# A change to a kernel

A Trainium2 kernel in raw Bass. Each change is traced through the code before it is run; then its result is given, and at the end why.

## The inputs

From the reference program:

~~~python
D_MODEL = 1024
BATCH = 1
SEQ = 512
DEPTH = 1
N_META = 16
CHUNK = 64
N_PAD = CHUNK - N_META
GLA_HEADS = 4
GLA_DK = 128
GLA_DV = 256
GLA_KEY = GLA_HEADS * GLA_DK
GLA_VAL = GLA_HEADS * GLA_DV
GATE_RANK = 16
GATE_TAU = 16.0
SSM_WIDTH = D_MODEL
SSM_GROUP = 16
SSM_GROUPS = SSM_WIDTH // SSM_GROUP
SSM_STATE = 64
D_FF = 4 * D_MODEL
EPS = 1e-6
Q_END = GLA_KEY
K_END = Q_END + GLA_KEY
V_END = K_END + GLA_VAL
R_END = V_END + GLA_VAL
A_END = R_END + GATE_RANK
U_END = A_END + SSM_WIDTH
G1_END = U_END + D_MODEL
IN_WIDTH = G1_END + D_MODEL
N_HEADS = 8
QK_NOPE_DIM = 64
QK_ROPE_DIM = 32
V_HEAD_DIM = 64
Q_LORA_RANK = 384
KV_LORA_RANK = 256
ROPE_BASE = 10000.0
Q_BLOCK = 128
QK_DIM = QK_NOPE_DIM + QK_ROPE_DIM
ATTN_WIDTH = N_HEADS * V_HEAD_DIM
CONV_CHANNELS = 512
CONV_KERNEL = 31
N_GROUPS = 4
EXPERTS_PER_GROUP = 8
TOP_K_IN_GROUP = 2
D_EXPERT = 128
IN_COLS = Q_LORA_RANK + KV_LORA_RANK + QK_ROPE_DIM + 2 * CONV_CHANNELS + 2 * D_MODEL
def setup_inputs(seed=0):
    out = dict(first_inputs(seed))
    for name, value in second_inputs(seed + 1).items():
        if name != "x":
            out[name + "_2"] = value
    return out
def setup_inputs(seed=0):
    import zlib
    import numpy as np
    out = dict(_drawn_inputs(seed))
    spreads = {}
    factors = {'a_re': 8.0,
     'b_re': 3.301,
     'b_im': 3.365,
     'c_re': 3.314,
     'c_im': 3.359,
     'b_glu': 4.515,
     'ada_b_2': 5.447,
     'norm1_g_2': 8.0,
     'norm2_g_2': 8.0,
     'q_norm_g_2': 8.0,
     'w_uq_2': 4.716,
     'kv_norm_g_2': 8.0,
     'conv_b_2': 8.0,
     'conv_ln_g_2': 8.0,
     'conv_ln_b_2': 8.0,
     'router_group_b_2': 8.0,
     'router_expert_b_2': 8.0,
     'final_norm_g_2': 2.754}
    for name, (base, spread) in spreads.items():
        noise = np.random.default_rng([zlib.crc32(name.encode()), seed]).standard_normal(out[name].shape)
        drawn = base * np.exp(spread * noise) if base else spread * noise
        out[name] = __import__('jax').numpy.asarray(drawn.astype(out[name].dtype))
    for name, factor in factors.items():
        out[name] = (out[name] * factor).astype(out[name].dtype)
    return out
~~~

## The kernel

This version passes the check below. Parts that the changes do not touch are left out, as marked.

~~~python
from contextlib import ExitStack
import math
import numpy as np
import concourse.bass as bass
from concourse import mybir
F32 = mybir.dt.float32
I32 = mybir.dt.int32
U32 = mybir.dt.uint32
F32R = mybir.dt.float32r
BF16 = mybir.dt.bfloat16
ALU = mybir.AluOpType
ACT = mybir.ActivationFunctionType
AX = mybir.AxisListType.X
EPS = 1e-6
NT = 528
RING = 3
# ... lines 17 to 21 left out
VEC = [("g_mix_pre", 8), ("b_gate", 4), ("gla_norm_g", 8), ("b_glu", 16), ("g_mix_post", 8),
# ... lines 23 to 36 left out
PLAN = ([("k", i) for i in range(2)] + [("v", i) for i in range(4)] + [("q", i) for i in range(2)]
# ... lines 38 to 82 left out
    def sig(self, *names):
        self.n += 1
        for name in names:
            self.table[name] = (self.sem, self.n)
        return self.sem, 1
    def own(self):
        return self.sem, self.n
    def end(self, *name):
        self.table[name] = (self.sem, self.n)
    def wait_ge(self, sem, value):
        if value > self.met.get(sem.name, 0):
            self.g.wait_ge(sem, value)
            self.met[sem.name] = value
class Banks:
    def __init__(self, banks):
        self.banks, self.place = banks, {}
# ... lines 99 to 103 left out
        before = self.tenant.get(i)
# ... lines 105 to 108 left out
    def close(self, *tile):
        self.open.discard(tile)
        i = self.place[tile]
        self.order.remove(i)
        self.order.append(i)
    def at(self, *tile):
        return self.banks[self.place[tile]][:, :]
def program(nc, W, wmoe, mcst, vecs, cst, xT, wal, wgu, bc, rw, posr, posc, xslot, yslot, prep, bbar, ushuf, yshuf, kpad, out):
    ctx = ExitStack()
    with ctx:
        MUL, ADD, SUB, MAX = ALU.mult, ALU.add, ALU.subtract, ALU.max
# ... lines 120 to 122 left out
        ring_landed = [semaphore(f"ring_landed{i}") for i in range(RING)]
        slot_landed = [semaphore(f"slot_landed{i}") for i in range(RING + 3)]
# ... lines 125 to 146 left out
        def at(*name):
            if not counted:
                return values.get(name, (pe_done, 0))
            return values[name]
# ... lines 151 to 154 left out
        banks = Banks([ctx.enter_context(nc.psum_tensor(f"bank{i}", [128, 512], F32)) for i in range(8)])
        ringt = sbt("ring", [128, RING, 2048])
        wst = sbt("wsplit", [128, 2, 2, 2048], F32R)
        vt = sbt("vecs", [128, NVEC])
        ct = sbt("cst", [128, NCST])
# ... lines 160 to 162 left out
        def tile(name, at_, *dims, dt=F32):
            n = math.prod(dims)
            a = nc.alloc_sbuf_tensor_at(name, [128, n], dt, offset=base + 4 * at_)[:, :]
            if len(dims) == 2:
                a = a.rearrange("p (a b) -> p a b", b=dims[1])
            if len(dims) == 3:
                a = a.rearrange("p (a b c) -> p a b c", b=dims[1], c=dims[2])
            return a
        def vec(name):
            o, n = VOFF[name]
            return vt[:, o:o + n]
        def con(name):
            o, n = COFF[name]
# ... lines 176 to 185 stand in the diff
        alow, e1 = tile("a_low", 14528, NT), tile("exp_gate", 16208, 4, NT)
        Q, VV, VM = tile("q", 18320, 4, 512), tile("v", 20368, 4, 1024), tile("v_meta", 24464, 1024)
        U, O = tile("u", 25488, 8, 8, 66), tile("o", 29712, 8, 512)
        ex, QK = tile("decays", 14528, 3, NT), tile("qk", 16112, 4, 512)
        dc, S, SC = tile("chunk_decay", 4288, 2, 9), tile("gla_state", 33808, 8, 256), tile("gla_scores", 35856, 2, 512)
        kst, ksm = tile("k_tokens", 4312, 4, 128), tile("k_meta", 18160, 128)
        unread = tile("unread_squares", 33296, 256)
        OT = [QK[:, 2 * z:2 * z + 2, :].rearrange("p a (b d) -> p (a b) d", d=256) for z in range(2)]
        BC, EB, EA = tile("bc", 27600, 4, 512), tile("phasors", 33808, 9, 2, 32), tile("phasors8", 34384, 9, 2, 32)
# ... lines 195 to 199 left out
        TT = [tile(f"toeplitz{z}", o, 8, 128) for z, o in enumerate((19312, 20336))]
        KS, skip, own = tile("kernel_rows", 36880, 2, 240), adat[:, 0:16], adat[:, 16:32]
# ... lines 202 to 205 left out
        zgt = [tile(f"zg_row{j}", o, 512) for j, o in enumerate((2112, 2640, 3168, 1056, 3696, 1584, 23976, 24488))]
# ... lines 207 to 274 left out
        HALVES = ((0, 264), (264, NT))
# ... lines 276 to 311 left out
        def tensor(g):
            p = Tally(g, pe_done, values)
            banks.begin()
            def fresh(*tile_):
                b, before = banks.take(*tile_)
                if before:
                    p.wait_ge(*at("free", *before))
                return b
            def mm(o, l, r, first, last_):
                return g.matmul(o, l, r, start=first, stop=last_, skip_group_check=True)
            def three(o, wh, wl, xh, xl, first, last_):
                mm(o, wh, xh, first, False)
                mm(o, wh, xl, False, False)
                return mm(o, wl, xh, False, last_)
            def weights(n, nk, size):
                return [split_in(n, z)[:, 0:size].rearrange("p (k m) -> p k m", k=nk) for z in range(2)]
            def linear(name, i, cuts, nk=8, size=2048, each=None, beside=None, after=None):
                n = UNIT[name, i]
                wh, wl = weights(n, nk, size)
                per = size // nk // 128
                p.wait_ge(*at("low_part", 0) if n == 0 else at("low", n))
                if each and i == 0:
                    grown = [(j, tag, xh, xl, fresh(name, j, tag)[:, 0:xh.shape[2]]) for j in range(per) for tag, xh, xl in cuts]
                    for k in range(nk):
                        p.wait_ge(*at(each, k))
                        if n == 0 and k == 4:
                            p.wait_ge(*at("low_part", 1))
                        for j, tag, xh, xl, b in grown:
                            m = slice(128 * j, 128 * j + 128)
                            t = three(b, wh[:, k, m], wl[:, k, m], xh[:, k, :], xl[:, k, :], k == 0, k == nk - 1)
                            if k == nk - 1:
                                t.then_inc(*p.sig((name, j, tag), ("used", n)))
                        if beside and k:
                            beside(k - 1)
                    for j, tag, *_ in grown:
                        banks.close(name, j, tag)
                    if beside:
                        beside(nk - 1)
                    return
                for j in range(per):
                    m = slice(128 * j, 128 * j + 128)
                    for tag, xh, xl in cuts:
                        b = fresh(name, per * i + j, tag)[:, 0:xh.shape[2]]
                        for k in range(nk):
                            t = three(b, wh[:, k, m], wl[:, k, m], xh[:, k, :], xl[:, k, :], k == 0, k == nk - 1)
                            if k == nk - 1:
                                t.then_inc(*p.sig((name, per * i + j, tag), ("used", n)))
                            if after:
                                after(nk * j + k)
                        banks.close(name, per * i + j, tag)
            halves = [(n, xnh[:, :, lo:hi], xnl[:, :, lo:hi]) for n, (lo, hi) in enumerate(HALVES)]
            xr = [(0, xnh[:, :, 16:NT], xnl[:, :, 16:NT])]
            idle = fresh("idle")
            def keep_busy(n):
                for _ in range(n):
                    t = mm(idle[:, 0:128], ones, ident, True, True)
# ... lines 368 to 372 left out
            for m, lo in enumerate((0, 128, 256, 384, 400)):
                t = mm(b[:, m:m + 1], sq[:, 0, lo:lo + 128], ones[:, 0:1], m == 0, m == 4)
# ... lines 375 to 379 left out
            for m in range(4):
                mm(b[:, 128 * m:128 * m + 128], rt5[:, m:m + 1].to_broadcast([128, 128]), ident, True, True)
            mm(b2[:, 0:16], rt5[:, 4:5].to_broadcast([128, 128]), ident[:, 112:128], True, True).then_inc(*p.sig(("ms", "scale")))
            banks.close("ms", "scale")
# ... lines 384 to 398 stand in the diff
                b = [fresh("kt", cb, e) for e in range(2)]
                for q in range(4):
                    for k in range(2):
                        for e in range(2):
                            r, o = slice(64 * e, 64 * e + 64), 512 * k + 64 * cb + 16 * q
                            t = mm(b[e][32 * q:32 * q + 32, 0:128], BCf[r, o:o + 32], WO[cb % 2][r, k, 144 * q:144 * q + 128], k == 0, k == 1)
# ... lines 405 to 407 left out
                banks.close("kt", cb, 1)
            for half in range(2):
                for kg in range(2):
# ... lines 411 to 420 stand in the diff
                        t.then_inc(*p.sig(("v", half, m), ("used", n)))
                        if kg:
                            banks.close("v", half, m)
                    if half == 1:
                        kernels(kg)
                if half == 0:
                    p.wait_ge(*at("a_low"))
                    p.wait_ge(wgu_landed, 16)
# ... lines 429 to 435 stand in the diff
                linear("q", i, xr)
                kernels(2 + i)
            linear("u", 0, halves)
            kernels(4)
            def turn_o(h):
                p.wait_ge(*at("o_scaled", h))
                for dv in range(2):
                    b = fresh("ot", h, dv)
                    for m in range(4):
                        t = g.transpose(b[:, 128 * m:128 * m + 128], OT[h % 2][:, m, 128 * dv:128 * dv + 128], ident)
                    t.then_inc(*p.sig(("ot", h, dv)))
                    banks.close("ot", h, dv)
            for h in range(4):
                z = h % 2
                hv = slice(256 * h, 256 * h + 256)
                p.wait_ge(*at("k_in", h))
                b = fresh("scores", h)
                for m in range(4):
                    c = slice(128 * m, 128 * m + 128)
                    t = mm(b[:, c], QK[:, 2 * z + 1, c], QK[:, 2 * z, c], True, True)
                t.then_inc(*p.sig(("scores", h)))
# ... lines 457 to 463 stand in the diff
                    t = g.transpose(b[:, 128 * m:128 * m + 128], K[:, h, 16 + 128 * m:144 + 128 * m], ident)
                t.then_inc(*p.sig(("kst", h)))
                banks.close("kst", h)
                for n, cc in enumerate(SETS):
                    p.wait_ge(*at("k_meta", h) if n == 0 else at("k_tokens", h))
                    b = fresh("add", h, n)
# ... lines 470 to 476 stand in the diff
                    t.then_inc(*p.sig(("add", h, n), ("added", h)))
                    banks.close("add", h, n)
                if h in (0, 2):
                    kernels(5 + h)
                if h == 0:
                    linear("u", 1, halves)
                    kernels(6)
                else:
                    linear("zg", h - 1, xr, after=lambda c: turn_o(h - 1) if c == 7 else None)
                p.wait_ge(*at("masked", h))
                p.wait_ge(*at("state", h))
                for k in range(2):
                    b = fresh("o", h, k)
                    for i in range(2):
                        m = 2 * k + i
                        o = slice(256 * i, 256 * i + 256)
                        mm(b[:, o], SC[:, z, 128 * m:128 * m + 128], VV[:, m, hv], i == 0, False)
                        for e in range(2):
                            c = 2 * m + e
                            t = mm(b[64 * e:64 * e + 64, o], Q[:, h, 64 * c:64 * c + 64], S[:, c, :], False, i == 1)
# ... lines 497 to 660 left out
            for hf in range(2):
                for i in range(2 - 2 * hf, 16 - 2 * hf):
# ... lines 663 to 674 left out
                    else:
                        c, kg = (i - 8) // 2, (i - 8) % 2
# ... lines 677 to 679 left out
                        p.wait_ge(*at("f_split", 16 * hf + 8 * kg + 7))
# ... lines 681 to 899 left out
            mm(b[:, 16:32], ones, ogf, True, True).then_inc(*p.sig(("ranks",)))
# ... lines 901 to 989 left out
            for m in range(4):
                for hf in range(2):
                    b = fresh("by_token", m, hf)
                    p.wait_ge(*at("last_y", hf))
                    mm(b, OHT[:, 128 * m:128 * m + 128], YS[:, hf, :], True, True).then_inc(*p.sig(("by_token", m, hf)))
                    banks.close("by_token", m, hf)
        def scalar(g):
            a = Tally(g, act_done, values)
            def high(n):
# ... lines 999 to 1003 left out
                g.activation(split_in(n, 0), ringt[:, n % RING, :], ACT.Copy).then_inc(*a.sig(("high", n)))
# ... lines 1005 to 1008 left out
            def copies(name, i, per, cuts, out_of, scale=None):
                for j in range(per * i, per * i + per):
                    for c in range(cuts):
                        a.wait_ge(*at(name, j, c))
                        b, o = banks.at(name, j, c), out_of(j, c)
                        if scale is None:
                            g.activation(o, b[:, 0:o.shape[1]], ACT.Copy).then_inc(*a.sig(("free", name, j, c), (name + "_out", j, c)))
                        else:
                            g.activation(o, b[:, 0:o.shape[1]], ACT.Copy, scale=scale).then_inc(*a.sig(("free", name, j, c), (name + "_out", j, c)))
# ... lines 1018 to 1025 left out
            def high_part(n, z):
                w = slice(1024 * z, 1024 * z + 1024)
                a.wait_ge(*landed(n))
                g.activation(wst[:, side(n), 0, w], ringt[:, n % RING, w], ACT.Copy).then_inc(*a.sig(("high_part", n, z), ("high", n)))
            a.wait_ge(*at("one"))
            g.activation(small[:, 40:41], small[:, 40:41], ACT.Sqrt).then_inc(*a.sig())
            for k in range(8):
# ... lines 1033 to 1035 left out
                g.activation(sq[:, 1 + (k - 1) % 3 if k else 0, :], HT0[:, k, :], ACT.Square).then_inc(*a.sig(("sq", k)))
# ... lines 1037 to 1039 left out
            high_part(0, 0)
            high_part(0, 1)
            for k in range(8):
                a.wait_ge(*at("xn_value", k))
# ... lines 1044 to 1051 stand in the diff
            a.wait_ge(*at("xn", 7))
            a.wait_ge(*at("ssm_angle"))
            g.activation(rho8, mag, ACT.Exp, scale=8.0).then_inc(*a.sig(("rho8",)))
# ... lines 1055 to 1060 stand in the diff
            next_high("k", 1)
            copies("k", 1, 2, 2, lambda j, c: K[:, j, slice(*HALVES[c])])
# ... lines 1063 to 1073 stand in the diff
                    a.wait_ge(*at("gate", h, z))
                    g.activation(e1[:, h, lo:hi], banks.at("gate", h, z)[:, 0:hi - lo], ACT.Abs, bias=bg[:, h:h + 1]).then_inc(*a.sig(("gate_abs", h, z)))
            next_high("v", 2)
# ... lines 1077 to 1083 left out
            def kernel_out(cb):
# ... lines 1085 to 1088 left out
                for e in range(2):
                    a.wait_ge(*at("kt", cb, e))
                    g.activation(KS[:, e, 112:240], banks.at("kt", cb, e)[:, 0:128], ACT.Copy).then_inc(
# ... lines 1092 to 1107 left out
            def u_row(j, stored):
                for c in range(2):
                    a.wait_ge(*at("u", j, c))
                    o = U[:, j, :, 33 * c:33 * c + 33].rearrange("p s c -> p c s")
                    g.activation(o, in_chunks(banks.at("u", j, c)[:, 0:264]), ACT.Copy).then_inc(*a.sig(("free", "u", j, c), ("u_out", j, c)))
                a.wait_ge(*a.own())
                g.dma_start(ushuf[j].rearrange("s p c -> p s c"), U[:, j, :, :]).then_inc(stored, 16)
            def row_copy(name, j, o):
                a.wait_ge(*at(name, j, 0))
                g.activation(o, banks.at(name, j, 0), ACT.Copy).then_inc(*a.sig(("free", name, j, 0)))
# ... lines 1118 to 1120 left out
            def gate_row(j):
# ... lines 1122 to 1129 left out
                g.activation(o[1], b, ACT.Copy).then_inc(*a.sig(("free", "r", j, 0), ("r_out", j)))
# ... lines 1131 to 1139 left out
            def head_scaled(h):
                z = h % 2
                a.wait_ge(*at("inverse", "root", h))
                for m in range(4):
                    g.activation(OT[z][:, m, :], OT[z][:, m, :], ACT.Copy,
# ... lines 1145 to 1155 left out
            u_row(1, u_stored)
            for h in range(4):
                z = h % 2
# ... lines 1159 to 1165 stand in the diff
                    kernel_out(4)
                if h:
                    head_squares(h - 1)
# ... lines 1169 to 1191 left out
            def moduli(cb):
                if cb > 1:
                    a.wait_ge(*at("scanned", cb - 2))
                g.activation(RHO[:, cb % 2, :, 1:65], rho8[:, 4 * cb:4 * cb + 4].unsqueeze(2).to_broadcast([128, 4, 64]), ACT.Copy).then_inc(
                    *a.sig(("moduli", cb)))
            def weights_turned(cb):
                for k in range(2):
                    a.wait_ge(*at("gt", cb, k))
                    g.activation(GT[:, k, :], banks.at("gt", cb, k), ACT.Copy).then_inc(*a.sig(("free", "gt", cb, k), ("g_turned", cb, k)))
            def across_out(cb):
# ... lines 1202 to 1204 left out
                for e in range(2):
                    a.wait_ge(*at("across", cb, e))
                    g.activation(YA[z][:, e::2, :], banks.at("across", cb, e)[:, 0:256].rearrange("p (q c) -> p q c", q=4), ACT.Copy).then_inc(
# ... lines 1208 to 1219 left out
            a.wait_ge(*at("end", "gla", "pe"))
            a.wait_ge(*at("end", "gla", "dve"))
# ... lines 1222 to 1244 left out
            def mixed_high(lo):
                for k in range(lo, lo + 4):
                    g.activation(in_chunks(gh[:, k, :]), by_token(k), ACT.Copy).then_inc(*a.sig(("g_high", k)))
# ... lines 1248 to 1270 left out
            for k in range(8):
                if k in (0, 7):
                    a.wait_ge(*at("r_gated", 6 + k // 7))
                g.activation(oh[:, k, :], O[:, k, :], ACT.Copy).then_inc(*a.sig(("o_high", k)))
# ... lines 1275 to 1281 left out
            for i in range(4):
                next_high("glua", i)
                next_high("glub", i)
                for j in (2 * i, 2 * i + 1):
# ... lines 1286 to 1293 left out
                    g.activation(mh[:, j, :], SZ[:, j, :], ACT.Copy).then_inc(*a.sig(("m_high", j)))
# ... lines 1295 to 1323 left out
            for i in range(2):
                next_high("wo", i)
                for j in (2 * i, 2 * i + 1):
# ... lines 1327 to 1329 left out
                    g.activation(Z[:, j, :], b, ACT.Copy).then_inc(*a.sig(("free", "wo", j, 0), ("wo_out", j)))
            next_high("wo", 2)
            root_table()
            def wo_rows(j, z):
# ... lines 1334 to 1336 left out
                g.activation(Z[:, j, TK[z]], b, ACT.Copy).then_inc(*a.sig(("free", "wo", j, z), ("wo_out", j, z)))
# ... lines 1338 to 1470 left out
            for name, lo, n, h in (("q_ms", 0, 3, qlh), ("kv_ms", 3, 2, kvh)):
# ... lines 1472 to 1476 left out
                for k in range(n):
                    a.wait_ge(*at("lat_value", lo + k))
                    g.activation(h[:, k, :], LAT[:, lo + k, :], ACT.Copy).then_inc(*a.sig(("lat_high", lo + k)))
# ... lines 1480 to 1487 left out
            for i in range(2):
                if i:
                    next_high("uq", i)
                for h in range(4 * i, 4 * i + 4):
                    j, e = 4 * i + 2 + (h % 4) // 2, h % 2
                    a.wait_ge(*at("uq", j, 0))
                    g.activation(QH[0:64, h, :], banks.at("uq", j, 0)[64 * e:64 * e + 64, :], ACT.Copy).then_inc(
                        *a.sig(("free", "uq", j, 0), ("nope_ready",)))
            next_high("kv", 0)
            for h in range(8):
                a.wait_ge(*at("kh", h // 2))
                g.activation(KH[0:64, h, :], banks.at("kh", h // 2)[64 * (h % 2):64 * (h % 2) + 64, :], ACT.Copy).then_inc(
# ... lines 1500 to 1506 left out
            def probs_out(h):
                for kb in range(4):
# ... lines 1509 to 1511 left out
                    g.activation(PT[4 * (h % 2) + kb], banks.at("pt", h, kb), ACT.Copy).then_inc(*a.sig(("free", "pt", h, kb), ("probs_t", h)))
            for m in range(4):
                a.wait_ge(*at("v2", m))
                g.activation(V2[:, m, :], banks.at("v2", m), ACT.Copy).then_inc(*a.sig(("free", "v2", m), ("v2_ready",)))
# ... lines 1516 to 1518 left out
            for h in range(8):
# ... lines 1520 to 1522 left out
                if h % 2:
                    a.wait_ge(*at("attended", h // 2))
                    g.activation(ath[:, h // 2, :], banks.at("pv", h // 2), ACT.Copy).then_inc(*a.sig(("at_high", h // 2)))
# ... lines 1526 to 1530 left out
                elif h == 3:
                    a.wait_ge(*at("conv_var"))
                    g.activation(rs, banks.at("conv_var"), ACT.Copy).then_inc(*a.sig(("free", "conv_var")))
# ... lines 1534 to 1542 left out
            for c in range(4):
                a.wait_ge(*at("conv_silu", c))
                g.activation(cvh[:, c, :], CO[:, c, :], ACT.Copy).then_inc(*a.sig(("cv_high", c)))
            next_high("oa", 1)
            for i in range(2):
                if i == 0:
                    next_high("oc", 0)
                for j in range(4 * i, 4 * i + 4):
                    a.wait_ge(*at("mixed2", j))
                    g.activation(m2h[:, j, :], GA[:, j, :], ACT.Copy).then_inc(*a.sig(("m2_high", j)))
# ... lines 1553 to 1563 left out
            def rows_out(r, hf):
                a.wait_ge(*at("rows", r, hf))
                g.activation(ROWS[:, r, 512 * hf:512 * hf + 512], banks.at("rows", r, hf), ACT.Copy).then_inc(
# ... lines 1567 to 1576 left out
            def tokens(name, o, m):
                for hf in range(2):
                    a.wait_ge(*at(name, m, hf))
                    g.activation(o[:, m, 512 * hf:512 * hf + 512], banks.at(name, m, hf), ACT.Copy).then_inc(
# ... lines 1581 to 1594 left out
            def part(c):
# ... lines 1596 to 1605 left out
                g.activation(parts[y][:, 0, :], slots[c % NS], ACT.Copy).then_inc(*a.sig(("part_high", c)))
            def turn_block(n):
                z = n % 2
                for hf in range(2):
# ... lines 1610 to 1612 left out
                    g.activation(XH[z][:, 4 * hf:4 * hf + 4, :], banks.at("xt", n, hf).rearrange("p (k m) -> p k m", k=4), ACT.Copy).then_inc(
                        *a.sig(("xt_high", n, hf)))
            def turn_hidden(n, pr):
# ... lines 1616 to 1618 left out
                g.activation(TH[:, pr % 2, :], banks.at("th", n, pr)[:, 0:256], ACT.Copy).then_inc(*a.sig(("th_high", n, pr)))
            def gate(n, pr):
# ... lines 1621 to 1636 left out
            g.activation(OHT, banks.at("last_hot"), ACT.Copy).then_inc(*a.sig(("free", "last_hot"), ("hot_turned",)))
# ... lines 1638 to 1657 left out
        def low(t, g, n):
            t.wait_ge(*at("high", n))
            hi = split_in(n, 0).bitcast(F32)
            g.tensor_tensor(split_in(n, 1), ringt[:, n % RING, :], hi, SUB).then_inc(*t.sig(("low", n), ("released", n)))
        def low_part(t, g, n, z):
            w = slice(1024 * z, 1024 * z + 1024)
            t.wait_ge(*at("high_part", n, z))
            hi = wst[:, side(n), 0, w].bitcast(F32)
            g.tensor_tensor(wst[:, side(n), 1, w], ringt[:, n % RING, w], hi, SUB).then_inc(*t.sig(("low_part", z)))
        def vector(g):
# ... lines 1668 to 1690 left out
            for k in range(9):
                if k < 8:
                    for w, c in (("scale", slice(0, 512)), ("tail", slice(512, NT))):
# ... lines 1694 to 1709 stand in the diff
                g.tensor_scalar(n, n, -MAGIC, None, ADD).then_inc(*v.sig())
                v.wait_ge(*v.own())
                g.scalar_tensor_tensor(out=r, in0=n, scalar=-C1, in1=theta, op0=MUL, op1=ADD).then_inc(*v.sig())
# ... lines 1713 to 1717 left out
            def product(o, x, y):
# ... lines 1719 to 1726 left out
                g.tensor_tensor(o[:, :, 0, :], t[0], t[1], SUB).then_inc(*v.sig())
# ... lines 1728 to 1743 left out
            def turns(cb):
# ... lines 1745 to 1756 left out
                g.tensor_tensor(o[0], t[0], t[1], SUB).then_inc(*v.sig())
                g.tensor_tensor(o[1], t[2], t[3], ADD).then_inc(*v.sig(("turns", cb)))
            def last_weights():
                v.wait_ge(weights_stored[1], 48)
                v.wait_ge(*at("kt", 5, 1))
                for c in range(2):
# ... lines 1763 to 1767 left out
                    for k, (x, y, sign) in enumerate(((0, 1, 1.0), (1, 0, -1.0))):
# ... lines 1769 to 1772 left out
                        g.scalar_tensor_tensor(out=WO[1][:, k, 288 * c:288 * c + 288], in0=b[0], scalar=sign, in1=b[1], op0=MUL, op1=SUB).then_inc(
                            *v.sig(("weights_out", 7)))
            def weights_out(cb):
# ... lines 1776 to 1785 left out
                for k, (x, y, sign) in enumerate(((0, 1, 1.0), (1, 0, -1.0))):
# ... lines 1787 to 1790 left out
                    g.scalar_tensor_tensor(out=WO[z][:, k, :], in0=tD[:, 0, :], scalar=sign, in1=tD[:, 1, :], op0=MUL, op1=SUB).then_inc(
                        *v.sig(("weights_out", cb)))
            def parameters():
# ... lines 1794 to 1811 left out
                g.tensor_tensor(q1, q1, q2, SUB).then_inc(*v.sig())
# ... lines 1813 to 1820 left out
                g.tensor_tensor(ta, ta, tb, SUB).then_inc(*v.sig())
# ... lines 1822 to 1858 left out
            unit(EA[:, 1])
            phasors(EA)
            next_low("v", 0)
            for cb in range(4):
                turns(cb)
            next_low("v", 1)
            alow_out()
            weights_out(0)
            for h in range(4):
                for z, (lo, hi) in enumerate(HALVES):
                    v.wait_ge(*at("gate_abs", h, z))
                    g.tensor_scalar(LA[:, h, lo:hi], banks.at("gate", h, z)[:, 0:hi - lo], bg[:, h:h + 1], 0.0, ADD, ALU.min).then_inc(
                        *v.sig(("free", "gate", h, z)))
# ... lines 1872 to 1875 left out
            for h in range(4):
                v.wait_ge(*at("gate_ln", h))
                g.tensor_tensor(LA[:, h, :], LA[:, h, :], e1[:, h, :], SUB).then_inc(*v.sig(("log_gate", h)))
# ... lines 1879 to 1884 left out
            def decays(h):
# ... lines 1886 to 1895 left out
                g.tensor_tensor(chunks(ex0), cx, cx[:, :, 32:33].to_broadcast([128, 8, 64]), SUB).then_inc(*v.sig(("in_decay", h)))
                g.tensor_tensor(chunks(ex1[:, 16:NT]), cx[:, :, 63:64].to_broadcast([128, 8, 64]), cx, SUB).then_inc(*v.sig())
                g.tensor_tensor(ex1[:, 0:16], cs[:, 15:16].to_broadcast([128, 16]), cs[:, 0:16], SUB).then_inc(*v.sig(("out_decay", h)))
            def scale(h):
# ... lines 1900 to 1905 left out
                g.tensor_tensor(ki, K[:, h, 16:NT], ki, MUL).then_inc(*v.sig(("k_in", h)))
# ... lines 1907 to 1910 left out
                g.tensor_tensor(K[:, h, :], K[:, h, :], ex1, MUL).then_inc(*v.sig(("k_state", h)))
# ... lines 1912 to 1995 left out
            def scan(cb):
# ... lines 1997 to 2004 left out
                g.tensor_tensor(t[2], s[0], e[:, 1], MUL).then_inc(*v.sig(("free", "sx", cb, 0)))
                v.wait_ge(*at("sx", cb, 1))
                g.tensor_tensor(t[1], s[1], e[:, 1], MUL).then_inc(*v.sig())
                g.tensor_tensor(t[3], s[1], e[:, 0], MUL).then_inc(*v.sig(("free", "sx", cb, 1)))
                v.wait_ge(*v.own())
                g.tensor_tensor(Zs[:, 0, :], tr[:, 0, :], tr[:, 1, :], ADD).then_inc(*v.sig())
                g.tensor_tensor(Zs[:, 1, :], tr[:, 2, :], tr[:, 3, :], SUB).then_inc(*v.sig())
# ... lines 2012 to 2029 left out
                g.tensor_tensor(SX[:, 1, :], flat[:, 768:1024], flat[:, 256:512], SUB).then_inc(*v.sig(("states", cb)))
# ... lines 2031 to 2038 left out
            v.wait_ge(*at("end", "gla", "pe"))
            v.wait_ge(*at("end", "gla", "act"))
# ... lines 2041 to 2060 left out
            for k in range(8):
                v.wait_ge(*at("o_high", k))
                g.tensor_tensor(ol[:, k, :], O[:, k, :], oh[:, k, :].bitcast(F32), SUB).then_inc(*v.sig(("o_split", k)))
            for k in range(8):
                v.wait_ge(*at("g_high", k))
                v.wait_ge(*v.own())
                g.tensor_tensor(in_chunks(gl[:, k, :]), by_token(k), in_chunks(gh[:, k, :].bitcast(F32)), SUB).then_inc(*v.sig(("g_split", k)))
# ... lines 2068 to 2208 left out
            for hf in range(2):
                for i in range(2 - 2 * hf, 16):
                    n = UNIT["f1", 8 * hf + i] if i < 8 else UNIT["f2", 8 * hf + i - 8]
                    beside = PLAN[n + 1][0] == "ada"
# ... lines 2213 to 2581 left out
            def turn_block(n):
                z = n % 2
                for hf in range(2):
# ... lines 2585 to 2587 left out
                    g.tensor_tensor(XL[z][:, k, :], b, XH[z][:, k, :].bitcast(F32), SUB).then_inc(*v.sig(("free", "xt", n, hf), ("xt_split", n, hf)))
            def turn_hidden(n, pr):
                z = pr % 2
                v.wait_ge(*at("th_high", n, pr))
                g.tensor_tensor(TL[:, z, :], banks.at("th", n, pr)[:, 0:256], TH[:, z, :].bitcast(F32), SUB).then_inc(
# ... lines 2593 to 2601 left out
                g.tensor_tensor(d[:, 0], d[:, 0], gu[:, :, 1, :], MUL).then_inc(*v.sig(("free", "gu", n, pr)))
# ... lines 2603 to 2666 left out
        def gpsimd(g):
# ... lines 2668 to 2682 left out
            for k in (1, 3, 5, 7):
                q.wait_ge(*at("xn_high", k))
                q.wait_ge(*q.own())
                g.tensor_tensor(xnl[:, k, :], HT0[:, k, :], xnh[:, k, :].bitcast(F32), SUB).then_inc(*q.sig(("xn", k)))
# ... lines 2687 to 2730 left out
            q.wait_ge(*at("end", "gla", "pe"))
            q.wait_ge(*at("end", "gla", "act"))
            q.wait_ge(*at("end", "gla", "dve"))
# ... lines 2734 to 2764 left out
            g.tensor_copy(KH[64:96, :, :], kpe[64:96, :].unsqueeze(1).to_broadcast([32, 8, 512])).then_inc(*q.sig(("kpe_ready",)))
# ... lines 2766 to 2770 left out
            def gather(c):
# ... lines 2772 to 2775 left out
                elif c < RING:
                    q.wait_ge(*at("low", max(n for n in SPL if n % RING == c)))
                g.indirect_dma_start(slots[c % NS], None, wmoe, indexed(x)).then_inc(slot_landed[c % NS], 16)
# ... lines 2779 to 2798 left out
        def sync(g):
            s = Tally(g, None, values)
            def load(n):
                if n == RING:
                    s.wait_ge(*at("low_part", 0))
# ... lines 2804 to 2809 stand in the diff
                    load(n)
            for i in range(4):
                g.dma_start(HT0[:, 2 * i:2 * i + 2, :], xT[:, 2 * i:2 * i + 2, :]).then_inc(x_landed[i], 16)
            g.dma_start(ct[:, :], cst[:, 0:NCST]).then_inc(cst_landed, 16)
            load(0)
            g.dma_start(vt[:, :], vecs[:, 0:NVEC]).then_inc(vecs_landed, 16)
            load(1)
# ... lines 2817 to 2823 stand in the diff
            s.wait_ge(*at("zeros"))
            for b in range(NB):
                g.dma_start(xslot[128 * b:128 * b + 128, :], zt).then_inc(slots_cleared, 16)
            g.dma_start(yslot[128 * (NB - 1):128 * NB, :], zt[:, 0:1024]).then_inc(slots_cleared, 16)
            here = UNIT["u", 2] + RING + 1
            loads(RING + 1, UNIT["zg", 1] + RING)
# ... lines 2830 to 2832 left out
            loads(UNIT["zg", 1] + RING, here)
# ... lines 2834 to 2838 left out
                g.dma_start(US[cb % 2].rearrange("p g c -> p (g c)"), ushuf[cb].rearrange("s (h g) c -> (s h) (g c)", g=8)).then_inc(us_landed[cb % 2], 16)
            s.wait_ge(u_stored, 64)
            s.wait_ge(*at("k_state", 3))
            s.wait_ge(*at("ot", 2, 1))
# ... lines 2843 to 2850 stand in the diff
                    s.wait_ge(*at("across", cb - 2, 1))
                g.dma_start(PK[cb % 2], prep[cb]).then_inc(prep_landed[cb % 2], 16)
            def load_kernels(cb):
# ... lines 2854 to 2882 left out
            for i in range(2):
                g.dma_start(X[:, 4 * i:4 * i + 4, :], xT[:, 4 * i:4 * i + 4, 16:NT]).then_inc(res_landed[i], 16)
# ... lines 2885 to 2891 left out
            g.dma_start(RW, rw).then_inc(route_landed, 16)
            g.dma_start(MCT, mcst[:, 0:MC]).then_inc(route_landed, 16)
            g.dma_start(iota, mcst[:, MC:MC + 128]).then_inc(iota_landed, 16)
# ... lines 2895 to 2923 left out
def lay(w, n):
    K, N = w.shape
# ... lines 2926 to 2948 left out
    own = p[:, None] % 32 == np.arange(16)[None, :]
    return np.concatenate([c[n] for n, _ in CST] + [own], axis=1).astype(np.float32), m.astype(np.float32)
def layout(a):
# ... lines 2952 to 2979 left out
    ex = e.transpose(1, 2, 4, 6, 5, 3, 0, 7).reshape(4096, 2048)
    dn = a["expert_w_down_2"][0].reshape(16, 2, 128, 1024).transpose(0, 2, 1, 3).reshape(2048, 2048)
    q = a["w_uq_2"][0].reshape(384, 8, 96)
    turned_q = np.concatenate([q[:, :, 80:96], q[:, :, 64:80]], axis=2)
    q = lay(np.concatenate([x[:, 4 * i:4 * i + 4].reshape(384, -1) for i in range(2) for x in (q[:, :, 64:96], turned_q, q[:, :, 0:64])], axis=1), 512)
    parts["uq"] = np.concatenate([q, np.zeros((2, 128, 512), np.float32)], axis=2)
    W = np.stack([parts[n][i] for n, i in PLAN])
    two = lambda v: v.reshape(32, 128).T
    v = {n: col(a[n]) for n, _ in VEC if n in a and n not in ("a_re", "a_im", "log_step", "conv_w_2")}
    skip = np.zeros((4, 32, 8, 2), np.float32)
# ... lines 2990 to 2992 left out
    v["log_step"] = two(np.broadcast_to(a["log_step"][0][:, None], (64, 64)))
    rb = np.concatenate([a["router_group_b_2"][0], a["router_expert_b_2"][0]])
    v["rb"] = np.broadcast_to(rb, (128, 36))
    vecs = np.concatenate([v[n] for n, _ in VEC] + [skip.reshape(128, 16)], axis=1)
    cst, mcst = constants()
    b3 = lambda t: t.reshape(32, 128, 16).transpose(1, 0, 2).reshape(128, 512)
    c3 = lambda t: b3(t.transpose(0, 2, 1))
    bc = np.stack([b3(a["b_re"][0]), b3(a["b_im"][0]), c3(a["c_re"][0]), c3(a["c_im"][0])], axis=1)
    xT = np.concatenate([a["meta_tokens"], a["x"][0]], axis=0).T.reshape(8, 128, NT).transpose(1, 0, 2)
# ... lines 3002 to 3009 stand in the diff
    from concourse.bass_utils import run_bass_kernel_spmd as _run
    arrays = {k: np.ascontiguousarray(v) for k, v in layout({k: np.asarray(v) for k, v in inputs.items()}).items()}
    nc = _bacc.Bacc("TRN2", target_bir_lowering=False, num_devices=1)
# ... lines 3013 to 3024 left out
    return np.ascontiguousarray(r.results[0]["out_y"].reshape(1, 512, 1024))
~~~

## The check

Each version is built for the chip and then run in the instruction-level simulator with its race detector on. The run must end, and the outputs must be finite and agree with the reference within bounds. A version can fail by a data race, a semaphore race, a deadlock, NaN or inf, wrong values, a read of memory that it has not written, or a refusal by the build. The simulator fills memory that was never written with NaN and refuses most reads of bytes that still belong to an earlier tile.

## Change 1, to the kernel above

~~~diff
--- before.py
+++ after.py
@@ -176,10 +176,10 @@
             return ct[:, o:o + n]
         ident, ones, eps = con("ident"), con("ones"), con("eps")
         HT0 = tile("x_in", 0, 8, NT)
-        walt, wgut = tile("wal", 4224, 8, 16), tile("wgu", 4352, 512)
+        walt, wgut = tile("wal", 15952, 8, 32), tile("wgu", 4352, 512)
+        xm = tile("x_meta", 13920, 8, 32)
         xnh, xnl = tile("xn_high", 4864, 8, NT, dt=F32R), tile("xn_low", 9088, 8, NT, dt=F32R)
         sq, rst = tile("squares", 13312, 4, NT), tile("rstd", 15424, NT)
-        walh, wall = tile("wal_high", 15952, 8, 16, dt=F32R), tile("wal_low", 16080, 8, 16, dt=F32R)
         zt = tile("zeros", 36376, ROW)
         K, LA = tile("k", 0, 4, NT), tile("log_a", 2112, 4, NT)
         PW, rho8, P32 = tile("powers", 13312, 9, 2, 32), tile("chunk_modulus", 13888, 32), tile("ssm_small", 14176, 11, 32)
@@ -384,15 +384,21 @@
             banks.close("ms", "tail")
             keep_busy(8)
             banks.close("idle")
-            for i in range(2):
-                linear("k", i, halves, each="xn")
-            for h, (lo, hi) in enumerate(HALVES):
-                b = fresh("alow", h)[0:16, 0:hi - lo]
-                p.wait_ge(*at("wal"))
-                for k in range(8):
-                    t = three(b, walh[:, k, :], wall[:, k, :], xnh[:, k, lo:hi], xnl[:, k, lo:hi], k == 0, k == 7)
-                t.then_inc(*p.sig(("alow", h)))
-                banks.close("alow", h)
+            def low_rank(k):
+                if k not in (3, 7):
+                    return
+                b = [(fresh if k == 3 else banks.at)("alow", h) for h in range(2)]
+                p.wait_ge(wal_landed, 16)
+                p.wait_ge(*at("xn_value", k))
+                for h, (lo, hi) in enumerate(HALVES):
+                    for e in range(4):
+                        r = slice(32 * e, 32 * e + 32)
+                        t = mm(b[h][r, 0:hi - lo], walt[:, k - 3 + e, :], HT0[:, k - 3 + e, lo:hi], k == 3, k == 7)
+                    if k == 7:
+                        t.then_inc(*p.sig(("alow", h)))
+                        banks.close("alow", h)
+            linear("k", 0, halves, each="xn", beside=low_rank)
+            linear("k", 1, halves, each="xn")
             def kernels(cb):
                 p.wait_ge(*at("weights_out", cb))
                 p.wait_ge(*at("parameters"))
@@ -411,10 +417,16 @@
                     n = UNIT["v", 2 * half + kg]
                     wh, wl = weights(n, 4, 2048)
                     p.wait_ge(*at("low", n))
-                    for m in range(5):
-                        lo, hi = (16 + 128 * m, 144 + 128 * m) if m < 4 else (0, 16)
+                    b = fresh("v", half, 4) if kg == 0 else banks.at("v", half, 4)
+                    p.wait_ge(*at("x_meta"))
+                    for k in range(4):
+                        t = mm(b[32 * k:32 * k + 32, :], xm[:, 4 * kg + k, :], ringt[:, n % RING, 512 * k:512 * k + 512], kg == 0, kg == 1)
+                    t.then_inc(*p.sig(("v", half, 4), ("meta_read", n)))
+                    if kg:
+                        banks.close("v", half, 4)
+                    for m in range(4):
+                        lo, hi = 16 + 128 * m, 144 + 128 * m
                         b = fresh("v", half, m) if kg == 0 else banks.at("v", half, m)
-                        b = b if m < 4 else b[0:16, :]
                         for k in range(4):
                             t = three(b, xnh[:, 4 * kg + k, lo:hi], xnl[:, 4 * kg + k, lo:hi], wh[:, k, :], wl[:, k, :],
                                       kg == 0 and k == 0, kg == 1 and k == 3)
@@ -429,7 +441,7 @@
                     for h in range(4):
                         for z, (lo, hi) in enumerate(HALVES):
                             b = fresh("gate", h, z)[:, 0:hi - lo]
-                            mm(b, wgut[0:16, 128 * h:128 * h + 128], alow[0:16, lo:hi], True, True).then_inc(*p.sig(("gate", h, z)))
+                            mm(b, wgut[:, 128 * h:128 * h + 128], alow[:, lo:hi], True, True).then_inc(*p.sig(("gate", h, z)))
                             banks.close("gate", h, z)
             p.end("end", "projections", "pe")
             for i in range(2):
@@ -457,7 +469,7 @@
                 banks.close("scores", h)
                 p.wait_ge(*at("k_state", h))
                 b = fresh("ksm", h)
-                g.transpose(b[0:16, 0:128], K[:, h, 0:16], ident).then_inc(*p.sig(("ksm", h)))
+                g.transpose(b[:, 0:128], K[:, h, 0:32].unsqueeze(1).to_broadcast([128, 4, 32]), ident).then_inc(*p.sig(("ksm", h)))
                 banks.close("ksm", h)
                 b = fresh("kst", h)
                 for m in range(4):
@@ -470,7 +482,7 @@
                     for k, c in enumerate(cc):
                         o = b[:, 256 * k:256 * k + 256]
                         if c == 0:
-                            t = mm(o, ksm[0:16, :], VM[0:16, hv], True, True)
+                            t = mm(o, ksm, VM[:, hv], True, True)
                         else:
                             r = slice(64 * ((c - 1) % 2), 64 * ((c - 1) % 2) + 64)
                             t = mm(o, kst[r, (c - 1) // 2, :], VV[r, (c - 1) // 2, hv], True, True)
@@ -1044,8 +1056,6 @@
                 g.activation(xnh[:, k, :], HT0[:, k, :], ACT.Copy).then_inc(*a.sig(("xn_high", k)))
                 if k in (3, 5):
                     high_part(1, k // 4)
-            a.wait_ge(wal_landed, 16)
-            g.activation(walh, walt, ACT.Copy).then_inc(*a.sig(("wal_high",)))
             a.wait_ge(vecs_landed, 16)
             g.activation(dt_, ls, ACT.Exp).then_inc(*a.sig(("dt",)))
             a.wait_ge(*at("xn", 6))
@@ -1055,6 +1065,8 @@
             g.activation(mag, mag, ACT.Exp).then_inc(*a.sig())
             g.activation(si, q1, ACT.Sin).then_inc(*a.sig())
             g.activation(co, q1, ACT.Abs).then_inc(*a.sig(("ssm_abs",)))
+            a.wait_ge(*at("alow", 1))
+            a.wait_ge(*at("x_meta"))
             copies("k", 0, 2, 2, lambda j, c: K[:, j, slice(*HALVES[c])])
             a.wait_ge(*at("ssm_cos"))
             g.activation(co, co, ACT.Sin).then_inc(*a.sig(("ssm_sin",)))
@@ -1063,11 +1075,11 @@
             next_high("v", 0)
             next_high("v", 1)
             def v_out(half):
-                for m in range(5):
-                    o = VV[:, m, 512 * half:512 * half + 512] if m < 4 else VM[0:16, 512 * half:512 * half + 512]
+                for m in (4, 0, 1, 2, 3):
+                    o = VV[:, m, 512 * half:512 * half + 512] if m < 4 else VM[:, 512 * half:512 * half + 512]
                     b = banks.at("v", half, m)
                     a.wait_ge(*at("v", half, m))
-                    g.activation(o, b if m < 4 else b[0:16, :], ACT.Copy).then_inc(*a.sig(("free", "v", half, m), ("v_out", half, m)))
+                    g.activation(o, b, ACT.Copy).then_inc(*a.sig(("free", "v", half, m), ("v_out", half, m)))
             v_out(0)
             for h in range(4):
                 for z, (lo, hi) in enumerate(HALVES):
@@ -1159,7 +1171,7 @@
                 a.wait_ge(*at("ksm", h))
                 if h:
                     a.wait_ge(*at("added", h - 1))
-                g.activation(ksm[0:16, :], banks.at("ksm", h)[0:16, 0:128], ACT.Copy).then_inc(*a.sig(("free", "ksm", h), ("k_meta", h)))
+                g.activation(ksm, banks.at("ksm", h)[:, 0:128], ACT.Copy).then_inc(*a.sig(("free", "ksm", h), ("k_meta", h)))
                 a.wait_ge(*at("kst", h))
                 g.activation(kst, banks.at("kst", h).rearrange("p (a m) -> p a m", a=4), ACT.Copy).then_inc(*a.sig(("free", "kst", h), ("k_tokens", h)))
                 if h == 0:
@@ -1694,16 +1706,19 @@
                         g.scalar_tensor_tensor(out=HT0[:, k, c], in0=HT0[:, k, c], scalar=vec("g_mix_pre")[:, k:k + 1],
                                                in1=banks.at("ms", w)[:, 0:c.stop - c.start], op0=MUL, op1=MUL).then_inc(
                             *v.sig(("xn_value", k), ("free", "ms", w)))
+                if k == 0:
+                    g.memset(xm[:, :, 16:32], 0.0).then_inc(*v.sig())
+                if k == 7:
+                    v.wait_ge(*v.own())
+                    g.tensor_copy(xm[:, :, 0:16], HT0[:, :, 0:16]).then_inc(*v.sig(("x_meta",)))
                 if k % 2:
                     v.wait_ge(*at("xn_high", k - 1))
                     g.tensor_tensor(xnl[:, k - 1, :], HT0[:, k - 1, :], xnh[:, k - 1, :].bitcast(F32), SUB).then_inc(*v.sig(("xn", k - 1)))
             next_low("k", 0)
-            v.wait_ge(*at("wal_high"))
-            g.tensor_tensor(wall, walt, walh.bitcast(F32), SUB).then_inc(*v.sig(("wal",)))
             def alow_out():
                 for h, (lo, hi) in enumerate(HALVES):
                     v.wait_ge(*at("alow", h))
-                    g.tensor_copy(alow[0:16, lo:hi], banks.at("alow", h)[0:16, 0:hi - lo]).then_inc(*v.sig(("free", "alow", h), ("a_low",)))
+                    g.tensor_copy(alow[:, lo:hi], banks.at("alow", h)[:, 0:hi - lo]).then_inc(*v.sig(("free", "alow", h), ("a_low",)))
             def reduce_angle(r, theta, n):
                 g.tensor_scalar(n, theta, 1.0 / (2 * math.pi), MAGIC, MUL, ADD).then_inc(*v.sig())
                 v.wait_ge(*v.own())
@@ -2804,6 +2819,8 @@
                     s.wait_ge(*at("low_part", 1))
                 elif n > RING:
                     s.wait_ge(*at("released", n - RING))
+                    if PLAN[n - RING][0] == "v":
+                        s.wait_ge(*at("meta_read", n - RING))
                 g.dma_start(ringt[:, n % RING, :], W[n]).then_inc(ring_landed[n % RING], 16)
             def loads(lo, hi):
                 for n in range(lo, min(hi, NU)):
@@ -2817,7 +2834,7 @@
             g.dma_start(walt, wal).then_inc(wal_landed, 16)
             g.dma_start(skip, vecs[:, NVEC:NVEC + 16]).then_inc(diag_landed, 16)
             g.dma_start(own, cst[:, NCST:NCST + 16]).then_inc(diag_landed, 16)
-            g.dma_start(wgut[0:16, :], wgu).then_inc(wgu_landed, 16)
+            g.dma_start(wgut, wgu).then_inc(wgu_landed, 16)
             load(2)
             g.dma_start(BC, bc).then_inc(bc_landed, 16)
             load(RING)
@@ -2843,8 +2860,6 @@
             shuffled(0)
             shuffled(1)
             s.wait_ge(*at("end", "gla", "pe"))
-            s.wait_ge(*at("end", "gla", "act"))
-            s.wait_ge(*at("end", "gla", "dve"))
             def load_prepared(cb):
                 if cb > 1:
                     s.wait_ge(*at("across", cb - 2, 0))
@@ -3002,8 +3017,8 @@
     rw = np.concatenate([a["router_group_w_2"][0], a["router_expert_w_2"][0]], axis=1)
     pos = a["positions_2"].reshape(512)
     three = lambda w: w.reshape(-1, 128, w.shape[1]).transpose(1, 0, 2)
-    return {"W": W, "wmoe": np.concatenate([ex, dn]), "mcst": mcst, "vecs": vecs, "cst": cst, "xT": xT, "wal": three(a["w_in"][0][:, 3072:3088]),
-            "wgu": a["w_gate_up"][0], "bc": bc, "rw": three(rw),
+    return {"W": W, "wmoe": np.concatenate([ex, dn]), "mcst": mcst, "vecs": vecs, "cst": cst, "xT": xT, "wal": np.pad(three(a["w_in"][0][:, 3072:3088]), ((0, 0), (0, 0), (0, 16))),
+            "wgu": np.tile(np.pad(a["w_gate_up"][0], ((0, 16), (0, 0))), (4, 1)), "bc": bc, "rw": three(rw),
             "posr": np.broadcast_to(pos, (128, 512)), "posc": pos.reshape(4, 128).T}
 def kernel(**inputs):
     import concourse.bacc as _bacc
~~~

### Trace

1. The hunks, in order.
 - Tiles: `walt` moves to 15952 as 8x32, new `xm` sits at 13920 as 8x32, `walh`/`wall` go.
 - PE: `low_rank` runs beside k unit 0; the three-pass alow loop goes.
 - PE: the v meta rows become four 32-row fp32 products into bank ("v",half,4), with new signal `meta_read`.
 - PE: the gate matmul contracts 128 rows; `ksm` transposes a 4x broadcast; the meta add uses all of `ksm` and `VM`.
 - ACT: the wal copy goes, waits on `alow`,1 and `x_meta` come in, `v_out` takes m=4 first, `ksm` is copied whole.
 - DVE: memset and copy for `xm`, no `wall`, `alow_out` on 128 partitions.
 - SP: `meta_read` wait, full `wgut` load, and two `end gla` waits removed.
 - Host: padded `wal`, padded and tiled `wgu`.

2. Space. `walt` takes 256 words, 15952..16208, exactly the old walh+wall range. `rst` ends at 15424+528=15952 and `e1` starts at 16208. `xm` spans 13920..14176; `rho8` ends at 13920 and `P32` starts at 14176. `sq` covers 13312..15424, so `xm` lies inside sq slot 1 (13840..14368).

3. Can the `xm` memset at k=0 hit live squares? It follows the two `scalar_tensor_tensor` of k=0, which read banks ("ms","scale") and ("ms","tail"). PE forms those from `rt5`, which comes from its earlier products of `sq[:, 0, ...]`, the sum over slots. The waits in front of this loop are left out, but the bank reads need them. The slots are dead by then.

4. `xm` contents. Columns 16..31 are zeroed for all 8 chunks. At k=7 `v.wait_ge(*v.own())` precedes the copy of `HT0[:, :, 0:16]`; the DVE wrote every normalised chunk itself, the slice 0:512 included. `x_meta` is a later DVE count than the memset, so PE's wait covers both.

5. `low_rank` by hand. `beside(k - 1)` calls it with k=3 when the loop is at 4: chunks 0,1,2,3 go to partition groups 0,32,64,96 with start set. After the loop k=7 gives chunks 4..7, start clear. Each group is its own quadrant, and the Trainium skill's PSUM page says the written bits are cleared per bank and quadrant, so four starts do not destroy each other. Operands are fp32 on both sides, 264 columns, one bank. `wal_landed` and `xn_value` are waited for; `xn_value`,3 implies the earlier chunks, all written in order by the DVE.

6. Arithmetic. Group e holds chunks e and e+4. `wgu` becomes 16→32 rows padded, tiled 4 times = 128x512, so the 128-row contraction adds the four partials. Rows 16..31 of each group are zero from the padded `wal` ([128,8,32]). All 128 rows of both alow banks are written before `alow_out` reads them, and `wgut` is loaded whole, so no NaN enters.

7. Banks. Four k banks are open plus two for alow: six of eight. Could `fresh("alow", h)` at k=3 wait for ever? Its previous tenant may be ("ms","scale"), whose free is signalled at DVE k=7. The DVE loop then needs only `xn_high` from ACT, and ACT needs `xn_value`; neither needs this PE work. It is a stall only.
 Later, v half 0 may take an alow bank, freed by `alow_out`. That comes after `next_low("v", 1)`, which needs high of unit 3 on wst side 1, whose last user is unit 1, k1, already computed. There is no cycle. Gates need `a_low` anyway, and their later banks come from v half 0, freed by `v_out(0)`, which precedes `gate_abs` on ACT.

8. HT0 now has a PE reader and a late DVE reader. K rows overwrite HT0 from word 0; ACT waits for `alow`,1 and `x_meta` first. PE matmuls complete in program order by the TensorE page, so `alow`,1 covers all the column tiles. `LA` (2112..4224) is written only after `gate_abs`, which follows PE's gates. Whether a hidden scratch tile lies in HT0 is in lines left out.

9. v meta rows. For half 0, kg 0: unit 2, `ringt[:, 2, 512*k : ...]`, xm chunks 0..3 into rows 0,32,64,96; kg 1: unit 3, slot 0, chunks 4..7, accumulated. `at("low", n)` comes after ACT's read of the landed slot, so the DMA is ordered before PE's read. Is the slot overwritten too soon? `released` covers only ACT and DVE, but load(5) also waits for `meta_read`,2, and loads 6,7,8 for units 3,4,5. Load(5) needs PE at unit 2 only, and `wgut` was issued before; no loop of waits appears.

10. `ksm`: rows 32a+i hold K token i. Product with VM row 32a+i sums the partials; rows i≥16 of VM are exact zeros, and K columns 16..31 are finite real tokens. The transpose reads K after `k_state`,h. `ksm` ends at 18288, below Q at 18320; `VM` ends at 25488. The broadcast input is 3-D with a zero step, 128 free elements; the partition comes from dim 0, and `rt5...to_broadcast` already feeds the same port with a zero step. How the builder's transpose treats three dims is not printed, a small open risk.

11. `ksm` rewriting still waits for `added`,h-1. `wgut` (4352..4864) against `kst` (4312..4824): ACT writes `kst` after PE's kst transposes, which follow the gates in order. `walt` against `ex` (14528..16112) and `QK`: their writes come after the gates, hence after alow.

12. Removed waits. DVE's `wal_high` wait guarded `walh`, now gone; the visible reuse of the squares area is covered by step 3. ACT's `wal_landed` moved to PE. On SP, `end gla act` and `end gla dve` went before `g.dma_start(PK[cb % 2], ...)`. The place of `PK` and the end of PE's gla part are left out. SP has waited for `end gla pe`, and PE's `turn_o` waits for `o_scaled`, so most ACT and DVE work of the heads is behind it; what may remain is work on the last heads, evacuation of their transposed outputs included. Whether PK overlaps bytes those still touch cannot be settled from printed lines.

13. Weighing. Every printed new access closes. The riskiest is PE reading `ringt` raw, closed by `s.wait_ge(*at("meta_read", n - RING))`, and the HT0 reads, closed by ACT's wait on `alow`,1. What remains open is a possible race on `PK` after the dropped waits, then hidden scratch in HT0. The forecast is a pass, with a data race as the chief alternative.

Verdict before the run: it passes the check (chance of passing: 71 in 100).

### Result

The version was refused by the build.

~~~text
AssertionError: matmul: the stationary operand (lhsT) lowers to [[2112, 128], [0, 4], [1, 32]], which must be a [K, M] pattern with exactly one free dimension (got 3 dims including the partition dim); slice or rearrange lhsT so its free dims merge (the compiler back end: "RHS AP can only have one free dimension")
  line 3038, in kernel: program(nc, **args)
  line 2934, in program: block.tensor(tensor)
  line 472, in tensor: g.transpose(b[:, 0:128], K[:, h, 0:32].unsqueeze(1).to_broadcast([128, 4, 32]), ident).then_inc(*p.sig(("ksm", h)))
~~~

## Trying a fix

The build refuses `g.transpose(b[:, 0:128], K[:, h, 0:32].unsqueeze(1).to_broadcast([128, 4, 32]), ident)`. Its input is the stationary operand: 2112 = 4*528 is the row of `K`, and the zero step of count 4 beside the unit step of count 32 gives two free dimensions where one is allowed. They cannot merge. Step 10 left this as an open risk; its precedent, the `rt5` broadcast, has one free dimension. A repair that keeps the change must still put K tokens 0..15 on all four partition groups, with finite values in the other rows, since `add` sums four partials of `VM`. Four identity products with `K[:, h, 0:32]` as stationary operand do so at the fault. The other new stationary operands, slices of `walt` and `xm`, `wgut` and `ksm`, have one free dimension.

~~~diff
--- before.py
+++ after.py
@@ -470,5 +470,7 @@
                 p.wait_ge(*at("k_state", h))
                 b = fresh("ksm", h)
-                g.transpose(b[:, 0:128], K[:, h, 0:32].unsqueeze(1).to_broadcast([128, 4, 32]), ident).then_inc(*p.sig(("ksm", h)))
+                for e in range(4):
+                    t = mm(b[32 * e:32 * e + 32, 0:128], K[:, h, 0:32], ident, True, True)
+                t.then_inc(*p.sig(("ksm", h)))
                 banks.close("ksm", h)
                 b = fresh("kst", h)
~~~

Each product has a [128, 32] stationary operand and writes one quadrant, so its start flag clears only its own written bits. All 128 rows are filled before ACT copies them, and the last product's signal covers the earlier ones by PE order. The counts keep one signal per head. The identity product needs finite `K`, which holds. The remaining risk is a fault the refusal hid, chiefly a race on `PK` after the dropped waits; a pass is more likely. Chance of passing: 77 in 100.

The patched version deadlocked.

~~~text
DeadlockException: Deadlock detected!
simulate(): machine quiescent with 55 timeline(s) still parked — deadlock:
  core 0 I-10705: parked on SemWait { wait: SyncWait { sync_type: semaphore, id: 101, ant_name: Some("act_done"), wait_mode: sem_ge_imm, wait_value: Some(39), wait_reg: None }, receive_overhead_ns: 7 }
  core 0 I-10707: parked on DeviceAcquire { device: Engine { engine: DVE, component: WAIT_STAGE }, role: OTHER, parts: DeviceParts { mask: 65535, mode: 0 } }
  core 0 I-10709: parked on DeviceAcquire { device: Engine { engine: DVE, component: WAIT_STAGE }, role: OTHER, parts: DeviceParts { mask: 65535, mode: 0 } }
  core 0 I-10711: parked on DeviceAcquire { device: Engine { engine: DVE, component: WAIT_STAGE }, role: OTHER, parts: DeviceParts { mask: 65535, mode: 0 } }
[cut]
~~~

### A second try, on top of the first

The first fault is gone: the build accepts the four products, and a deadlock it hid now shows, in a message that is cut. DVE is parked on `act_done` 39, likely `high` of unit 4, awaited in `next_low("v", 1)`. That split reuses side 0 and needs `used` of unit 2, the first V unit. `low_rank` now closes the alow banks after the k0 banks. k1 takes the two remaining banks and two k0 banks; V takes the other two k0 banks for m=4 and 0, then needs the alow banks for m=1 and 2. Only `alow_out` frees them, and it stands after `next_low("v", 1)`. Step 7 named unit 3 here and missed this cycle. One repair is to free alow before that wait, so the two DVE calls change places.

~~~diff
--- before.py
+++ after.py
@@ -1879,6 +1879,6 @@
             for cb in range(4):
                 turns(cb)
+            alow_out()
             next_low("v", 1)
-            alow_out()
             weights_out(0)
             for h in range(4):
~~~

`alow_out` needs only the alow products, which PE issues before k1. It then frees both banks, V finishes unit 2, ACT splits unit 4 and `next_low("v", 1)` proceeds. No count of signals changes, and the `alow` tile is still written after `turns`. The eight gate banks then rotate through all banks, so later tenants keep their pattern. A race on `PK` after the dropped waits or a hidden overlap stays possible, which leaves a pass likely. Chance of passing: 80 in 100.

The patched version passed the check.

The run confirms that the exchange ends the deadlock and that the four products pass, though the patched version was not run on a chip. It cures both faults. `next_low("v", 1)` now stands behind the alow copies; nothing of the change is given up. The second cause guessed at the left-out lines of `take` and `next_low`. The dropped `end gla` waits were not tested alone.

## Why change 1 failed

The build's rule, read from its message, is that a stationary operand has exactly one free dimension, and `g.transpose` makes its input that operand. The earlier `K[:, h, 0:16]` kept the rule; a block of 32 columns repeated at step 0 cannot be one step and one count.

The second fault is one of order. An engine that frees a bank must not first wait, through other engines, for work that needs that bank. Before the change the alow products came after k1, so their banks were likely not among the five that V half 0 took next. DVE could then split the next V unit before `alow_out`. Run beside k0, they put their banks in V's way and made that order a cycle.

On a chip. The build refuses this version, so no program exists and nothing reaches a chip.

The trace in hindsight. Step 10 reached the operand and let it go. It took comfort from "`rt5...to_broadcast` already feeds the same port with a zero step", but that precedent settles only the zero step. `rt5[:, m:m + 1].to_broadcast([128, 128])` has one free dimension of 128. Writing out both patterns as step and count pairs would have shown the difference.

Step 7 asked the right question about the alow banks and answered "There is no cycle". It took `next_low("v", 1)` to need the high part of unit 3. In `tensor`, k unit 1 waits for `low` of unit 1, and DVE calls `next_low("k", 0)` for it, so the helper splits the unit after the named one. `next_low("v", 1)` is then unit 4 on side 0, whose last user is unit 2, the very V unit that waits for a bank.

Step 13 said "Every printed new access closes", although step 10 had left a risk open, and ranked a race on `PK` as the chief alternative. The patched version does not restore the two dropped `end gla` waits, and its simulator run reported no race.

To carry over. When a transpose or matmul gets a broadcast or rearranged stationary operand, write its pattern as step and count pairs and check that everything after the partition pair merges into one. When a change takes banks earlier, list the tenants again in order, and follow every wait that stands before the instruction that frees each bank, with the unit number that a helper really means.
